# A change to a kernel

A Trainium2 kernel in Tile. Each change is traced through the code before it is run; then its result is given, and at the end why.

## The inputs

From the reference program:

~~~python
D_MODEL = 1024
BATCH = 1
SEQ = 128
DEPTH = 2
DEC_BATCH = 1
DEC_SEQ = 256
PAST_LEN = 128
GRID_W = 64
N_S5_LAYERS = (DEPTH + 1) // 2
N_RET_LAYERS = DEPTH // 2
S5_WIDTH = D_MODEL // 2
CONV_WIDTH = D_MODEL - S5_WIDTH
S5_GROUP_CH = 16
S5_GROUPS = S5_WIDTH // S5_GROUP_CH
S5_STATE = 64
CONV_K = 3
HY_IN = S5_WIDTH + 3 * CONV_WIDTH
HY_MIX = S5_WIDTH + CONV_WIDTH
RET_HEADS = 8
RET_DK = D_MODEL // RET_HEADS
RET_DV = 2 * RET_DK
RET_QK = RET_HEADS * RET_DK
RET_V = RET_HEADS * RET_DV
RET_IN = 2 * RET_QK + 2 * RET_V
RET_CHUNK = 128
ROPE_BASE = 10000.0
MLP_HIDDEN = 4 * D_MODEL
N_MOD = 6
EPS = 1e-6
kernel_name = 'hybrid_s5_conv_retention_diffusion_step'
F32 = jnp.float32
~~~

The reference program's inputs, by name, type and shape:

~~~text
x_prompt: float32 [1, 128, 1024]
x_sample: float32 [1, 256, 1024]
state_s5_re: float32 [1, 1, 2, 32, 64]
state_s5_im: float32 [1, 1, 2, 32, 64]
state_ret: float32 [1, 1, 2, 8, 128, 256]
c: float32 [1, 1024]
c_ctx: float32 [1024]
norm1_w: float32 [2, 1024]
norm2_w: float32 [2, 1024]
ada_w: float32 [2, 1024, 6144]
ada_b: float32 [2, 6144]
hy_in_w: float32 [1, 1024, 2048]
hy_out_w: float32 [1, 1024, 1024]
s5_lam_re: float32 [1, 2, 32, 64]
s5_lam_im: float32 [1, 2, 32, 64]
s5_log_step: float32 [1, 2, 32]
s5_b_re: float32 [1, 2, 32, 64, 16]
s5_b_im: float32 [1, 2, 32, 64, 16]
s5_c_re: float32 [1, 2, 32, 16, 64]
s5_c_im: float32 [1, 2, 32, 16, 64]
s5_d: float32 [1, 512]
s5_glu_w: float32 [1, 512, 512]
s5_glu_b: float32 [1, 512]
conv_w: float32 [1, 3, 512]
conv_b: float32 [1, 512]
ret_in_w: float32 [1, 1024, 6144]
ret_out_w: float32 [1, 2048, 1024]
ret_gamma_logit: float32 [1, 2, 8]
ret_gn_w: float32 [1, 2048]
mlp_w1: float32 [2, 1024, 4096]
mlp_w2: float32 [2, 4096, 1024]
final_norm_w: float32 [1024]
~~~

## The kernel

This version passes the check below. Parts that the changes do not touch are left out, as marked.

~~~python
import math
from contextlib import ExitStack, nullcontext
import numpy as np
import concourse.bass as bass
import concourse.tile as tile
from concourse import mybir
F32 = mybir.dt.float32
F32R = mybir.dt.float32r
I32 = mybir.dt.int32
AF = mybir.ActivationFunctionType
ALU = mybir.AluOpType
MUL, ADD, SUB = ALU.mult, ALU.add, ALU.subtract
D = 1024
T = 384
NH = 8
DK = 128
DV = 256
EPS = 1e-6
RS = -1.0 / 8192
MAGIC = 12582912.0
LN2_HI = 0.693359375
LN2_LO = -2.12194440e-4
TWO_PI = 2.0 * math.pi
# ... lines 24 to 26 left out
STATE = 64
SEG = 32 * STATE
import itertools
STREAMS = (("ada0", 16), ("u", 4), ("conv", 12), ("ada1", 24), ("glu", 2), ("hyo", 8),
           ("mlp0", 64), ("rin", 48), ("rout", 16), ("mlp1", 64))
def sub_ap(t, offset, dims, p0=0, pn=128):
    base = t[p0:p0 + pn]
    ap0 = list(base.ap)[0]
    return bass.AP(tensor=base.tensor, offset=base.offset + offset, ap=[list(ap0)] + dims)
def drain(g):
    while True:
        try:
            next(g)
        except StopIteration as e:
            return e.value
def turns(a, b):
    while True:
        next(b, None)
        try:
            yield next(a)
        except StopIteration as e:
            for _ in b:
                pass
            return e.value
class Trunk:
    def __init__(self, tc, a, o, es, dbg=None):
        self.tc, self.nc, self.a, self.o, self.es, self.dbg = tc, tc.nc, a, o, es, dbg or {}
        pool = lambda **k: es.enter_context(tc.tile_pool(**k))
# ... lines 55 to 57 left out
        self.ps = pool(name="ps", bufs=1, space=bass.MemoryType.PSUM)
        self.at = {}
# ... lines 60 to 66 left out
    def name(self, s):
        self.uid += 1
        return f"{s}_{self.uid}"
    def ct(self, shape, dt=F32, nm="c"):
        n = self.name(nm)
        return self.cst.tile(shape, dt, name=n, tag=n)
    def unit(self, dt=F32, nm="u", tag="t", width=T):
        tag = tag if tag in self.ubufs else "u"
        return self.up.tile([128, T], dt, name=self.name(nm), tag=tag, bufs=self.ubufs[tag])[:, :width]
    def bank(self, tag="mm"):
        return self.ps.tile([128, 512], F32, name=self.name(tag), tag=tag,
                            bufs={"mm": 4, "aux": 3, "ada": 1}[tag])
    def dump(self, nm, ap):
        if nm in self.dbg:
            self.nc.sync.dma_start(self.dbg[nm], ap)
    @staticmethod
    def lat(t):
        return t.rearrange("p (b c) -> p b c", b=3)[:, 0::2, :]
    @staticmethod
    def lat2(t):
        return t.rearrange("p (b c) -> p b c", b=2)
    @property
    def halves(self):
        return (1, self.lat), (0, lambda t: t[:, 128:256])
    def wraw(self, stream, pool=None, nb=3):
        w = (pool or self.wp).tile([128, 1024], F32, name=self.name("w"), tag="w", bufs=nb)
        self.nc.sync.dma_start(w, self.a["wts"][self.at[stream]])
        self.at[stream] += 1
        return w
    def wchunk(self, stream, k, lo="dve", **kw):
        return self.wsplit(self.wraw(stream), k, lo, **kw)
    def wsplit(self, w, k, lo, pin=lambda i: i):
        nc = self.nc
        hi = self.wp.tile([128, 1024], F32R, name=self.name("wh"), tag="wh", bufs=2)
        lw = self.wp.tile([128, 1024], F32R, name=self.name("wl"), tag="wl", bufs=2)
        pin(nc.scalar.activation(hi, w, AF.Copy))
        (nc.gpsimd if lo == "pool" else nc.vector).tensor_sub(lw, w, hi.bitcast(F32))
        r = lambda t: t.rearrange("p (k n) -> p k n", k=k)
        return r(hi), r(lw)
    def whi(self, w):
        hi = self.wp.tile([128, 1024], F32R, name=self.name("wh"), tag="wh", bufs=2)
        self.nc.scalar.activation(hi, w, AF.Copy)
        return hi
    def wlo(self, w, hi, k):
        lw = self.wp.tile([128, 1024], F32R, name=self.name("wl"), tag="wl", bufs=2)
        self.nc.vector.tensor_sub(lw, w, hi.bitcast(F32))
        r = lambda t: t.rearrange("p (k n) -> p k n", k=k)
        return r(hi), r(lw)
    def mm3(self, out, wh, wl, xh, xl, start, stop):
        mm = self.nc.tensor.matmul
        mm(out, wh, xh, start=start, stop=False)
        mm(out, wh, xl, start=False, stop=False)
        mm(out, wl, xh, start=False, stop=stop)
    def split(self, t, lo="dve", tag="h"):
        hi, lw = self.unit(F32R, "hi", tag), self.unit(F32R, "lo", tag)
        self.nc.scalar.activation(hi, t, AF.Copy)
        (self.nc.vector if lo == "dve" else self.nc.gpsimd).tensor_sub(lw, t, hi.bitcast(F32))
        return hi, lw
    def dense_k_outer(self, stream, hs, order, lo="dve"):
        outs = [self.bank() for _ in range(4)]
        self.k_outer_part(stream, outs, hs, order, True, True, lo)
        return outs
    def k_outer_part(self, stream, outs, hs, order, first, last, lo="dve"):
        for _ in self.k_outer_gen(stream, outs, hs, order, first, last, lo):
            pass
    def k_outer_gen(self, stream, outs, hs, order, first, last, lo="dve", width=T):
        for c in range(len(order) // 2):
            wh, wl = self.wchunk(stream, 2, lo)
            for i in range(2):
                kc = order[2 * c + i]
                xh, xl = hs(kc)
                for n in range(4):
                    s = slice(128 * n, 128 * n + 128)
                    self.mm3(outs[n][:, :width], wh[:, i, s], wl[:, i, s], xh, xl,
                             first and c == 0 and i == 0, last and c == len(order) // 2 - 1 and i == 1)
                    yield 0.5
    def dense_tile(self, stream, hs, order, lo="dve", bank="mm", width=T):
        return drain(self.dense_tile_gen(stream, hs, order, lo, None, bank, width))
    def dense_tile_gen(self, stream, hs, order, lo="dve", first=None, bank="mm", width=T):
        out = self.bank(bank)
        n = len(order)
        for c in range(n // 8):
            wh, wl = first or self.wchunk(stream, 8, "pool" if lo == "both" and c % 2 else lo)
            for i in range(8):
                j = 8 * c + i
                xh, xl = hs(order[j])
                self.mm3(out[:, :width], wh[:, i], wl[:, i], xh, xl, j == 0, j == n - 1)
                yield 0.5
        return out
    def fill(self, us):
        self.credit += us
        while self.credit > 0 and self.bg is not None:
            try:
                self.credit -= next(self.bg)
            except StopIteration:
                self.bg = None
    def ada_gen(self, stream, targets, pool, nb, bank="ada"):
        nc = self.nc
        ps = self.bank(bank)
        for c in range(4):
            w = self.wraw(stream, pool, nb).rearrange("p (k j n) -> p k j n", k=2, j=4)
            for k in range(2):
                for j in range(4):
                    nc.tensor.matmul(ps[32 * j:32 * j + 32, :128], self.sct[:, 2 * c + k, :], w[:, k, j],
                                     start=c + k == 0, stop=c + k == 4, tile_position=(0, 32 * j))
            if c == 3:
                ev = self.cst.tile([128, 128], F32, name=self.name("adaev"), tag="adaev", bufs=2)
                nc.scalar.activation(ev, ps[:, :128], AF.Copy)
            yield 0.5
        yield 0.0
        m, fc = targets
        o = self.mod[:, 0, m, fc]
        col = ps[:, 128:256].rearrange("p (j c) -> p j c", j=4)
        b = self.ada_b[:, 0, m, fc]
        shape = [128, 4, 32]
        if len(o.shape) == 4:
            col = col.rearrange("p (m k) c -> p m k c", m=2)
            shape = [128, 2, 2, 32]
        nc.tensor.matmul(col, self.ident, b[..., None].to_broadcast(shape), start=True, stop=False)
        nc.tensor.matmul(ps[:, 128:256], ev, self.ident, start=False, stop=True)
        nc.scalar.copy(o, col[..., :2])
        yield 0.4
    ADA_REST = [(0, 5)] + [(1, m) for m in range(6)]
    def ada_dve(self, n):
        nc = self.nc
        for _ in range(n):
# ... lines 193 to 200 left out
            for cnd in range(2):
                junk = self.ap.tile([128, 1024], F32, name=self.name("junk"), tag="junk", bufs=1)
# ... lines 203 to 208 left out
    def ada_to(self, n):
        while self.ada_next < n:
            self.ada_dve(1)
            for m, l, k, wi in ((24, 1, 1, 2), (48, 1, 4, 3)):
                if self.ada_next == m:
                    self.ada_gain(l, k, wi)
    def ada_gain(self, l, m, wi, fcs=slice(0, 8)):
        nc = self.nc
        s = self.mod[:, l, m, fcs]
        n = s.shape[1]
        nc.vector.scalar_tensor_tensor(s, s, 1.0, self.nw[:, wi, fcs][:, :, None].to_broadcast([128, n, 2]),
                                       op0=ADD, op1=MUL)
# ... lines 221 to 225 left out
        for _ in range(3):
# ... lines 227 to 233 left out
    def rsqrt3(self, v, between=lambda: None):
        st = lambda nm, dt: self.cst.tile([128, 3], dt, name=self.name(nm), tag=nm, bufs=2)
        return self.rsqrt(v, st("rsq_i", I32), st("rsq_t", F32), between)
    def ssq(self, kc, x):
        nc = self.nc
        if kc == 0:
            self.acc = self.xp.tile([128, T], F32, name=self.name("acc"), tag="acc", bufs=1)
            nc.scalar.activation(self.acc, x, AF.Square)
            return
        q = self.xp.tile([128, T], F32, name=self.name("sq"), tag="sq", bufs=2)
        nc.scalar.activation(q, x, AF.Square)
        nc.vector.tensor_add(self.acc, self.acc, q)
    def norm_columns(self, between=lambda: None):
        st = self.square_sums(self.acc)
        between()
        return self.rsqrt3(self.mean(st), between)
    def square_sums(self, q):
        st = self.bank("aux")
        for b in range(3):
            self.nc.tensor.matmul(st[:, b:b + 1], q[:, 128 * b:128 * b + 128], self.ones[:, 0:1],
                                  start=True, stop=True)
        return st[:, :3]
    def mean(self, st):
        v = self.cst.tile([128, 3], F32, name=self.name("rsv"), tag="rsv", bufs=2)
        self.nc.vector.tensor_scalar(v, st, 1.0 / D, EPS, op0=MUL, op1=ADD)
        return v
    def spread(self, y):
        bc = self.bank("aux")
        for b in range(3):
            self.spread_block(y, b, bc)
        return bc[:, :T]
    def spread_block(self, y, b, bc):
        self.nc.tensor.matmul(bc[:, 128 * b:128 * b + 128], y[:, b:b + 1].to_broadcast([128, 128]),
                              self.ident, start=True, stop=True)
    def make_hi(self, kc, x, rs, l, msh, msc, hi):
        nc = self.nc
        sh, sc = self.mod[:, l, msh, kc], self.mod[:, l, msc, kc]
        for c, w in self.halves:
            nc.vector.scalar_tensor_tensor(w(x), w(x), sc[:, c:c + 1], w(rs), op0=MUL, op1=MUL)
            nc.scalar.activation(w(hi), w(x), AF.Identity, bias=sh[:, c:c + 1])
    def make_lo(self, kc, x, l, msh, hi, lw):
        sh = self.mod[:, l, msh, kc]
        for c, w in self.halves:
            self.nc.vector.scalar_tensor_tensor(w(lw), w(x), sh[:, c:c + 1], w(hi).bitcast(F32), op0=ADD, op1=SUB)
    def modulate(self, kc, l, msh, msc, t, pin=lambda i: i):
        sh, sc = self.mod[:, l, msh, kc], self.mod[:, l, msc, kc]
        for c, w in self.halves:
            pin(self.nc.scalar.activation(w(t), w(t), AF.Identity, bias=sh[:, c:c + 1], scale=sc[:, c:c + 1]))
    def hsplit(self, t, act):
        n = t.shape[1]
        nc = self.nc
        hi, lw = (self.hp.tile([128, T + 2], F32R, name=self.name("h"), tag="h", bufs=18)[:, :n] for _ in range(2))
        if act:
            nc.scalar.activation(hi, t, AF.Copy)
        else:
            nc.vector.tensor_copy(hi, t)
        nc.vector.tensor_sub(lw, t, hi.bitcast(F32))
        return hi, lw
    def first_group(self, stream, l, msh, msc):
        nc = self.nc
        xs = []
        for k in range(8):
            t = self.hp.tile([128, T + 2], F32, name=self.name("pre"), tag="pre", bufs=2)
# ... lines 297 to 303 left out
        with self.tc.manual_schedule(engines={mybir.EngineType.PE}):
            for i, _ in enumerate(self.k_outer_gen(stream, outs, lambda k: xs[k], list(range(8)), True, True,
# ... lines 306 to 308 left out
                if i == 15:
                    rs = self.hp.tile([128, T], F32, name=self.name("rs"), tag="rs", bufs=1)
                    nc.scalar.copy(rs, self.spread(cols))
            outs.append(self.dense_tile(stream, lambda k: xs[k], list(range(8)), bank="aux", width=T + 2))
        return outs, rs, xs
    def normed(self, rs, l, msh, msc):
        hs = []
        for k in range(8):
            t = self.unit(nm="t")
            self.nc.vector.tensor_mul(t, self.x[k], rs)
            self.modulate(k, l, msh, msc, t, self.tc.keep_in_program_order)
            hs.append(self.hsplit(t, k % 2))
        return hs
    def apply_norm(self, ps, rs, func):
        nc = self.nc
        b = self.cst.tile([128, 2], F32, name=self.name("nb"), tag="nb", bufs=2)
        nc.scalar.copy(b, ps[:, T:T + 2])
        t = self.unit(nm="t")
        nc.vector.tensor_mul(t, ps[:, :T], rs)
        nc.scalar.activation(self.lat(t), self.lat(t), func, bias=b[:, 1:2])
        nc.scalar.activation(t[:, 128:256], t[:, 128:256], func, bias=b[:, 0:1])
        return t
    def residual(self, kc, ps, l, mg):
# ... lines 332 to 334 left out
        q = self.xp.tile([128, T], F32, name=self.name("sq"), tag="sq", bufs=2) if kc == 7 else None
# ... lines 336 to 342 left out
        else:
            self.ssq(kc, x)
    def exp(self, pool, x, n):
        return drain(self.exp_gen(pool, x, n))
    def exp_gen(self, pool, x, n):
        nc = self.nc
        v = nc.vector
        mk = lambda dt=F32: pool.tile([128, n], dt, name=self.name("ex"), tag="ex_i" if dt == I32 else "ex", bufs=4)
# ... lines 351 to 395 left out
    def load_x(self, alloc):
        xs = []
        for k in range(8):
            xs.append(alloc(k))
            self.nc.sync.dma_start(xs[k], self.a["xt"][k])
        return xs
    def ada_pool(self, es):
        nc = self.nc
        self.ap = p = es.enter_context(self.tc.tile_pool(name="ada", bufs=1))
        self.ada_w = lambda: p.tile([128, 1024], F32, name=self.name("aw"), tag="aw", bufs=2)
        self.scr = self.ap.tile([128, 2, D], F32, name=self.name("scr"), tag="scr")
        for i in range(2):
            nc.sync.dma_start(self.scr[:, i], self.a["condr"][i:i + 1].to_broadcast([128, D]))
        nc.scalar.activation(self.scr, self.scr, AF.Silu)
    def hybrid(self):
        nc, tc, a = self.nc, self.tc, self.a
        v, g = nc.vector, nc.gpsimd
        with ExitStack() as es:
            pool = lambda **k: es.enter_context(tc.tile_pool(**k))
            self.ubufs = {"u": 18}
            self.up = pool(name="uA", bufs=1)
            sp = pool(name="s5", bufs=1)
            st = lambda shape, nm, p=sp: p.tile(shape, F32, name=nm, tag=nm)
            z = self.s5 = {}
            z["U4"] = st([128, 16, 96], "U4")
            z["M"] = st([128, 16, 4, 32], "M")
# ... lines 422 to 425 left out
            z["cpp"] = tc.tile_pool(name="cp", bufs=1, side="right")
            z["CP"] = st([128, 2, 32, 4, 2, 16], "CP", z["cpp"].__enter__())
            z["apc"] = st([128, 2, 4, 4, 2, 4], "apc")
            rp = pool(name="run", bufs=1)
            pp = tc.tile_pool(name="prep", bufs=1)
            z["pp"] = pp.__enter__()
            z["B"] = st([128, 2, 32, 16], "B", z["pp"])
            wdp = tc.tile_pool(name="wd", bufs=1)
            z["wdp"] = wdp.__enter__()
            z["lag"] = st([128, 2, 4, 2, 16], "lag", z["pp"])
            E = mybir.EngineType
            with tc.manual_schedule(engines={E.PE, E.DVE, E.Activation, E.Pool, E.SP}):
# ... lines 438 to 440 left out
                z["sxp"] = tc.tile_pool(name="sx", bufs=1, side="right")
                X = z["X"] = st([128, 97, 2, 2, 16], "X", z["sxp"].__enter__())
                g.tensor_copy(X[:, 0].rearrange("p r d q -> p d r q"), z["H0"])
                g.memset(X[:, 32], 0.0)
                z["app"] = tc.tile_pool(name="ada1", bufs=1, side="right")
                z["ap"] = z["app"].__enter__()
                us = [self.s5_rows(rp, t) for t in range(4)]
                self.s5_chunks(0, us)
                self.s5_chunks(1, us)
                lk, out = self.tr_gen(), self.outputs_gen(rp)
                for t in range(4):
                    for u in range(4):
                        self.s5_in(t, u)
                        self.fill(0.25)
                        if t == 2 and u == 3:
                            nc.scalar.mul(z["C"][:, 1], z["C"][:, 1], -1.0)
                            next(lk)
                        if u == 1 and t < 2:
                            self.s5_chunks(t + 2, us)
                self.s5_tables(0)
            es.enter_context(tc.manual_schedule(engines={E.PE}))
            self.scan_start()
            for k in range(63):
                self.scan_step(k)
                if k < 10:
                    next(lk, None)
                    next(lk, None)
                    self.fill(0.6)
                    if k == 9:
                        for _ in lk:
                            pass
                        pp.__exit__(None, None, None)
                        z["rp2"] = pool(name="run2", bufs=1)
                        z["xt"] = st([128, 4, 2, 2, 4, 96], "XT", pool(name="xt", bufs=1))
                        z["adag"] = self.ada_all()
                else:
                    self.fill(1.0)
                if k % 4 == 0:
                    next(out, None)
                if k == 31:
                    self.scan_final()
                if k in (35, 39, 43, 47):
                    self.s5_order((k - 35) // 4, 0, 64)
            for t in range(4):
                self.s5_order(t, 64, 96)
            self.dump("X", X)
            self.hybrid_rest(hs, rp, es)
    def outputs_gen(self, rp):
        for t in range(4):
            yield from self.s5_outputs(rp, t)
    def first_products(self, z, rp):
        nc, tc, a = self.nc, self.tc, self.a
        v, g = nc.vector, nc.gpsimd
        with tc.tile_pool(name="ada0", bufs=1, side="right") as ap:
            ts = self.load_x(lambda k: self.unit(nm="x"))
            s5 = self.s5_powers()
            step = lambda: next(s5, None)
            flat = [z[n].rearrange(r) for n, r in (("U4", "p a b -> p (a b)"), ("M", "p a b c -> p (a b c)"))]
            sq = lambda i: flat[i % 2][:, T * (i // 2):T * (i // 2) + T]
# ... lines 500 to 504 left out
            uo = [self.bank() for _ in range(4)]
            ada = [self.ada_gen("ada0", (slice(0, 2), slice(2 * p, 2 * p + 2)), ap, 5,
                                ("ada", "aux")[p % 2]) for p in range(4)]
            rs = self.xp.tile([128, T], F32, name="rs0", tag="acc", bufs=1)
            wb = self.bank("aux")
            def warm(n):
                for _ in range(n):
                    nc.tensor.matmul(wb[:, :128], self.ident, self.ident, start=True, stop=True)
            def chunks(p, n):
                for _ in range(n):
                    next(ada[p])
            def shift(p):
                drain(ada[p])
                self.ada_gain(0, 1, 0, slice(2 * p, 2 * p + 2))
            def modulate(p):
                for k in (2 * p, 2 * p + 1):
                    self.modulate(k, 0, 0, 1, ts[k])
                    hs.append((self.unit(F32R), self.unit(F32R)))
                    nc.scalar.activation(hs[k][0], ts[k], AF.Copy)
            def lows(p):
                for k in (2 * p, 2 * p + 1):
                    v.tensor_sub(hs[k][1], ts[k], hs[k][0].bitcast(F32))
            def u(k):
                wh, wl = wu[k // 2]
                for n in range(4):
                    s = slice(128 * n, 128 * n + 128)
                    self.mm3(uo[n][:, :T], wh[:, k % 2, s], wl[:, k % 2, s], hs[k][0], hs[k][1], k == 0, k == 7)
            drain(s5)
            nc.sync.dma_start(z["B"], a["s5b"])
            drain(self.s5_gain())
            self.s5_higher()
            warm(4)
            for k in range(8):
                for b in range(3):
                    nc.tensor.matmul(uo[b][:, :1], sq(k)[:, 128 * b:128 * b + 128], self.ones[:, 0:1],
                                     start=k == 0, stop=k == 7)
            var = self.cst.tile([128, 3], F32, name="rsv0", tag="rsv", bufs=2)
            for b in range(3):
                v.tensor_scalar(var[:, b:b + 1], uo[b][:, :1], 1.0 / D, EPS, op0=MUL, op1=ADD)
            cols = self.rsqrt3(var)
            chunks(0, 4)
            bc = self.spread(cols)
            nc.scalar.copy(rs, bc)
# ... lines 548 to 554 left out
            tr = self.s5_trs(0)
            next(tr)
            modulate(0)
            self.s5_dup(0, 2)
# ... lines 559 to 561 left out
            lows(0)
            next(tr)
            chunks(1, 1)
            wu.append(self.wlo(raw[0], wh, 2))
            raw.append(self.wraw("u"))
            for k in range(2, 8):
                v.tensor_mul(ts[k], ts[k], rs)
            for p in range(4):
                if p:
                    for i in range(4):
                        self.s5_dup(p, i)
                    tr = self.s5_trs(p)
                    next(tr)
                if p < 3:
                    shift(p + 1)
                u(2 * p)
                if p:
                    next(tr)
                if p < 3:
                    modulate(p + 1)
                    wh = self.whi(raw[p + 1])
                    pre = self.s5_pre(p + 1)
                    next(pre)
                else:
                    wh = self.whi(w)
                    self.s5_tables(1)
                u(2 * p + 1)
                next(tr)
                if p < 3:
                    drain(pre)
                    lows(p + 1)
                    wu.append(self.wlo(raw[p + 1], wh, 2))
                else:
                    z["first"] = self.wlo(w, wh, 8)
                if p == 0:
                    nc.sync.dma_start(z["C"], a["s5c"])
                if p < 2:
                    chunks(p + 2, 4)
                    raw.append(self.wraw("u"))
                elif p == 2:
                    w = self.wraw("conv")
                    nc.sync.dma_start(z["H0"], a["s5h0"])
                for _ in tr:
                    pass
            z["uo"] = uo
        return hs
    def tr_gen(self):
        for t in range(4):
            yield from self.s5_lk(t)
    def s5_powers(self):
        nc, z = self.nc, self.s5
        v = nc.vector
        pp = z["pp"]
        z["sm"] = sm = lambda n=32: pp.tile([128, n], F32, name=self.name("sp"), tag=f"sp{n}", bufs=20 if n == 32 else 3)
        lr, li = self.lam_re, self.lam_im
        ls, den, t0 = sm(), sm(), sm()
        v.tensor_copy(ls, self.lstep)
        yield
        def size():
            v.tensor_mul(den, lr, lr)
            yield
            v.tensor_mul(t0, li, li)
            yield
            v.tensor_add(den, den, t0)
            yield
            v.reciprocal(den, den)
            yield
        dt = yield from turns(self.exp_gen(pp, ls, 32), size())
        la, th, k, sn = sm(), sm(64), sm(), sm(64)
        v.tensor_mul(th[:, :32], li, dt)
# ... lines 632 to 634 left out
        def angle():
# ... lines 636 to 648 left out
            yield
        mag = yield from turns(self.exp_gen(pp, la, 32), angle())
        z["pw"] = pw = pp.tile([128, 2, 4, 32], F32, name="pw", tag="pw")
        z["f"] = f = sm(64)
# ... lines 653 to 664 left out
    def s5_higher(self):
        nc, z = self.nc, self.s5
        pw, sm = z["pw"], z["sm"]
        g = nc.vector
        for i, (a, b) in ((2, (1, 0)), (3, (1, 1))):
            (ar, ai), (br, bi) = ((pw[:, 0, n], pw[:, 1, n]) for n in (a, b))
            t1, t2, t3, t4 = (sm() for _ in range(4))
            for o, x, y in ((t1, ar, br), (t2, ai, bi), (t3, ar, bi), (t4, ai, br)):
                g.tensor_mul(o, x, y)
            g.tensor_sub(pw[:, 0, i], t1, t2)
            g.tensor_add(pw[:, 1, i], t3, t4)
    def s5_gain(self):
        nc, z = self.nc, self.s5
        v, g = nc.vector, nc.gpsimd
        B, f = z["B"], z["f"]
        bcj = lambda x, n: x[:, None, :, None].to_broadcast([128, n, 32, 16])
        P1, P2 = (z["pp"].tile([128, 2, 32, 16], F32, name=f"W{i}", tag=f"wsp{i + 2}") for i in (0, 1))
        v.tensor_mul(P2, B, bcj(f[:, 32:], 2))
        v.tensor_mul(P1, B, bcj(f[:, :32], 2))
        yield
        v.tensor_sub(B[:, 0], P1[:, 0], P2[:, 1])
        v.tensor_add(B[:, 1], P1[:, 1], P2[:, 0])
        yield
    def s5_tables(self, i):
        nc, z = self.nc, self.s5
        A = z["A"]
        pv = z["pw"].rearrange("p r k (t d q) -> p r k t d q", t=4, d=2)
        if i == 0:
            for r in range(2):
                nc.scalar.copy(z["apc"][:, r, :, :, 0, :], pv[:, r, :, :, 0, :])
                nc.scalar.copy(z["apc"][:, r, :, :, 1, :], pv[:, r, ::-1, :, 1, :])
            return
        for d in range(2):
            for o in range(2):
                for r in range(2):
                    w = A[:, o, :, r, d].rearrange("p s (t q) -> p s t q", t=4)
                    src = pv[:, o ^ r, 3, :, d, :][:, None].to_broadcast([128, 2, 4, 4])
                    nc.scalar.mul(w, src, -1.0 if r > o else 1.0)
    def s5_pre(self, t):
        nc, z = self.nc, self.s5
        v = nc.vector
        pp, B, pw = z["pp"], z["B"], z["pw"]
        z["W", t] = w = pp.tile([128, 2, 8, 4, 16], F32, name=f"wsp{t}", tag=f"wsp{t}")
        j = slice(8 * t, 8 * t + 8)
        nc.scalar.copy(w[:, :, :, 0], B[:, :, j])
        for r, (op, pairs) in enumerate(((SUB, ((0, 0), (1, 1))), (ADD, ((0, 1), (1, 0))))):
            pr = [pp.tile([128, 8, 3, 16], F32, name=self.name("pq"), tag=f"pq{i}", bufs=2) for i in range(2)]
# ... lines 712 to 717 left out
    def s5_w(self, t, d, r, q):
        w = self.s5["W", t][:, r, 4 * d + q]
        return w if d else w[:, ::-1]
    def s5_dup(self, t, u):
        nc, z = self.nc, self.s5
        d, r = divmod(u, 2)
        z["wd", u] = wd = z["wdp"].tile([128, 4, 4, 2, 16], F32, name=self.name("wd"), tag="wd", bufs=5)
        w = z["W", t][:, r, 4 * d:4 * d + 4]
        if d == 0:
            w = w[:, :, ::-1]
        for g in range(2):
            nc.scalar.mul(wd[:, :, :, g], w, self.half[:, g:g + 1])
    def s5_trs(self, t):
        nc, z = self.nc, self.s5
        for u in range(4):
            ps = self.bank("aux")
            wd = z["wd", u]
            for q in range(4):
# ... lines 736 to 743 left out
    def s5_rows(self, rp, t):
        x = rp.tile([128, T], F32, name=self.name("uc"), tag="t", bufs=4)
        (self.nc.vector.tensor_copy if t % 2 else self.nc.scalar.copy)(
            x.rearrange("p (s c) -> p s c", s=4), self.s5["uo"][t][:, :T].rearrange("p (c s) -> p s c", s=4))
        return x
    def s5_chunks(self, t, us):
        nc, z = self.nc, self.s5
        ps = self.bank("aux")
        for q in range(4):
            for s in range(4):
                nc.tensor.matmul(ps[32 * s:32 * s + 32, 96 * q:96 * q + 96], self.ident[:, 32 * q:32 * q + 32],
                                 us[t][:, 96 * s:96 * s + 96], start=True, stop=True, tile_position=(0, 32 * s))
        (nc.vector.tensor_copy if t % 2 else nc.scalar.copy)(
            z["U4"][:, 4 * t:4 * t + 4].rearrange("p q c -> p (q c)"), ps[:, :T])
    def s5_order(self, t, a, b):
        X, o = self.s5["X"], self.s5["xt"][:, t]
        q = slice(4 * t, 4 * t + 4)
        r = lambda x: x.rearrange("p c r q -> p r q c")
        pin = self.tc.keep_in_program_order
        pin(self.nc.scalar.copy(o[:, :, 0, :, a:b], r(X[:, a:b, :, 0, q])))
        pin((self.nc.vector.tensor_copy if b == 96 else self.nc.scalar.copy)(
            o[:, :, 1, :, 96 - b:96 - a], r(X[:, b - 1:a - 1 if a else None:-1, :, 1, q])))
    def s5_in(self, t, u):
        nc, z = self.nc, self.s5
        d, r = divmod(u, 2)
        ws = z["ws", t, u]
        ps = self.bank("aux")
        for q in range(4):
            nc.tensor.matmul(ps[:, 96 * q:96 * q + 96], ws[:, q], z["U4"][:, 4 * t + q], start=True, stop=True)
# ... lines 773 to 776 left out
        seg = src.rearrange("p q (s c) -> p q s c", s=3)
        q = slice(4 * t, 4 * t + 4)
        X = z["X"][:, :, r, d, q]
        copy(X[:, 1:].rearrange("p (s c) q -> p q s c", s=3)[:, :, :, :31], seg[:, :, :, :31])
        copy(X[:, 64::32].rearrange("p s q -> p q s"), seg[:, :, :2, 31])
    def s5_lk(self, t):
        nc, z = self.nc, self.s5
        pp = z["pp"]
        cb = pp.tile([128, 2, 8, 2, 16], F32, name=self.name("Cb"), tag="Cb", bufs=2)
        for g in range(2):
            nc.scalar.mul(cb[:, :, :, g], z["C"][:, :, 8 * t:8 * t + 8], self.half[:, g:g + 1])
        dg = pp.tile([128, 32], F32, name=self.name("dg"), tag="dg", bufs=2)
        nc.scalar.mul(dg, self.eye4, self.s5_d[:, t:t + 1])
        yield
        ps = self.bank("aux")
        for d in range(2):
            for r in range(2):
# ... lines 794 to 803 left out
        flat = lambda d, s: lag[:, d, s].rearrange("p g c -> p (g c)")
        mp = self.bank("aux")
        for tau in range(4):
            for i in range(3):
# ... lines 808 to 816 left out
    def s5_outputs(self, pool, t):
        nc, z = self.nc, self.s5
        g = nc.gpsimd
        C, CP, apc = z["C"], z["CP"], z["apc"]
        j = slice(8 * t, 8 * t + 8)
        av = lambda r: apc[:, r, :, t].rearrange("p k d q -> p (d q) k")[:, :, :, None].to_broadcast([128, 8, 4, 16])
        cv = lambda r: C[:, r, j][:, :, None, :].to_broadcast([128, 8, 4, 16])
        for r in range(2):
            z1, z2 = (pool.tile([128, 8, 4, 16], F32, name=self.name("Z"), tag=f"Z{i}", bufs=2 - i) for i in range(2))
# ... lines 826 to 831 left out
    def scan_start(self):
        z = self.s5
        b = self.bank("aux")
        z["Ap"], z["p"] = b[:, :256], b[:, 256:]
        self.nc.scalar.copy(z["Ap"], z["A"].rearrange("p o s r d q -> p (o s r d q)"))
    def scan_step(self, k):
        z, v = self.s5, self.nc.vector
        X, A, p = z["X"], z["Ap"], z["p"]
        if k < 32:
# ... lines 841 to 854 left out
    def scan_final(self):
        z = self.s5
        self.nc.scalar.copy(z["fin"], z["X"][:, 96].rearrange("p r d q -> p d r q"))
        self.nc.sync.dma_start(self.o["s5"], z["fin"])
    def conv(self, rp, i, cg, vv, bg):
        nc = self.nc
        g = nc.gpsimd
        cv = rp.tile([128, 388], F32, name=self.name("cv"), tag="cv", bufs=1)
# ... lines 863 to 866 left out
        tp = [rp.tile([128, 386], F32, name=self.name("tp"), tag=f"tp{w}", bufs=1) for w in range(3)]
# ... lines 868 to 876 left out
    def conv_gen(self, hs, rp):
        nc, z = self.nc, self.s5
        h = lambda k: hs[k]
        z["adag"] = None
        self.rb = {"b": 8, "t": 4}
        z["bt"] = bt = []
        unit = lambda dt=F32, tag="t": (rp if tag == "t" else z["rp2"]).tile(
            [128, T], dt, name=self.name("cvb"), tag=tag, bufs=self.rb[tag])
        count = [0.0]
        def ada():
            if z["adag"] is not None:
                count[0] += 1
                if count[0] % 2 == 0:
                    return next(z["adag"], 0.0)
            return 0.0
        for i in range(4):
            parts = []
            for w in range(3):
                n = 3 * i + w
                g = self.dense_tile_gen("conv", h, list(range(8)), "dve" if n == 1 else "pool",
                                        z.pop("first", None))
                ps = None
                while ps is None:
                    try:
                        yield next(g)
                    except StopIteration as e:
                        ps = e.value
                    yield ada()
                u = unit()
                nc.scalar.copy(u, ps[:, :T])
                parts.append(u)
            self.conv(z["rp2"], i, *parts)
            hi, lw = unit(F32R, "b"), unit(F32R, "b")
            nc.scalar.activation(hi, parts[0], AF.Copy)
            nc.gpsimd.tensor_sub(lw, parts[0], hi.bitcast(F32))
            bt.append((hi, lw))
        z["order"] = order = [4, 5, 6, 7, 0, 1, 2, 3]
        z["outs"] = outs = [self.bank() for _ in range(4)]
        for c in self.k_outer_gen("hyo", outs, lambda k: bt[k - 4], order[:4], True, False):
            yield c
            yield ada()
        for c in z["adag"]:
            yield c
    def ada_all(self):
        for m in (2, 3, 4):
            for f in range(0, 8, 4):
                yield from self.ada_gen("ada1", (m, slice(f, f + 4)), self.s5["ap"], 3,
                                        "aux" if f else "ada")
    def hybrid_rest(self, hs, rp, es):
        nc, tc, a, z = self.nc, self.tc, self.a, self.s5
        v, g = nc.vector, nc.gpsimd
        CP, U4, M = z["CP"], z["U4"], z["M"]
        ua, ub = self.up, {"u": 18}
        rb = self.rb
        zs = []
        self.up, self.ubufs = ua, ub
        for t in range(4):
            y = self.bank("aux")
            for tau in range(4):
                for i in range(5):
                    for q in range(4):
                        jp = 4 * t + q
                        if i == 0:
# ... lines 940 to 954 left out
        bt, outs, order = z["bt"], z["outs"], z["order"]
        for _ in z["adag"]:
            pass
        self.ada_gain(0, 4, 1)
        z["app"].__exit__(None, None, None)
        z["sxp"].__exit__(None, None, None)
        z["cpp"].__exit__(None, None, None)
        px = self.es.enter_context(tc.tile_pool(name="x", bufs=1, side="right"))
        self.hp = px
        self.xall = px.tile([128, 8, T], F32, name="x", tag="x")
        self.x = self.load_x(lambda k: self.xall[:, k])
        at = []
        for c in range(2):
            wh, wl = self.wchunk("glu", 4)
            for n in range(2):
                i = 2 * c + n
                ps = self.bank("aux")[:, :T]
                s = slice(128 * n, 128 * n + 128)
                for k in range(4):
                    self.mm3(ps, wh[:, k, s], wl[:, k, s], zs[k][1], zs[k][2], k == 0, k == 3)
# ... lines 975 to 984 left out
        mix = lambda k: at[k] if k < 4 else bt[k - 4]
        self.k_outer_part("hyo", outs, mix, order[4:], False, True, "pool")
        for i in range(4):
            self.residual(i, outs[i][:, :T], 0, 2)
        for i in range(4, 8):
            self.residual(i, self.dense_tile("hyo", mix, order, "pool" if i % 2 else "dve")[:, :T], 0, 2)
        for k in range(8):
            self.dump(f"x1_{k}", self.x[k])
    def mlp(self, l, ada, ada2):
        nc, tc = self.nc, self.tc
        v = nc.vector
        with tc.tile_pool(name=f"mlp{l}", bufs=1) as up:
# ... lines 997 to 1001 left out
            def act(r):
                nc.scalar.activation(r, r, AF.Square)
                hid.append(self.split(r, tag="g"))
                ada()
            for ps in outs:
                act(self.apply_norm(ps, rs, AF.Relu))
            for n in range(27):
                if l == 0 and n == 4:
                    self.lg = self.log_gamma(self.ap)
                act(self.apply_norm(self.dense_tile(f"mlp{l}", h, K8, width=T + 2), rs, AF.Relu))
            self.ada_to(8 if l == 0 else 56)
# ... lines 1013 to 1023 left out
    def log_gamma(self, p):
        v = self.nc.vector
        mk = lambda nm: p.tile([128, 16], F32, name=nm, tag=nm)
# ... lines 1027 to 1040 left out
    def retention(self, ada):
# ... lines 1042 to 1044 left out
        with ExitStack() as es:
            up = es.enter_context(tc.tile_pool(name="ret", bufs=1))
# ... lines 1047 to 1050 left out
            with tc.tile_pool(name="heads", bufs=1) as hp:
                os_, sq_st, ts = self.heads(hp, outs, rs, hs, es, ada)
            ahead = len(ts)
            self.up = es.enter_context(tc.tile_pool(name="mixed", bufs=1))
            n8 = lambda nm, dt=F32: self.up.tile([8, T], dt, name=self.name(nm), tag=nm, bufs=1)
# ... lines 1056 to 1061 left out
            one = self.up.tile([8, 8], F32R, name="one", tag="one")
# ... lines 1063 to 1065 left out
            for i in range(16):
# ... lines 1067 to 1069 left out
                if e == 0:
                    bc = self.bank("aux")
                    row = one[:, hd:hd + 1].to_broadcast([8, 128])
                    nc.tensor.matmul(bc[:, :T], row, rh, start=True, stop=False)
# ... lines 1074 to 1078 left out
                self.dump(f"w{i}", t)
                ada()
            wt = lambda k: ws[k]
            for n in range(2):
# ... lines 1083 to 1087 left out
    def gate(self, hs, step=lambda: None):
        ps = None
        g = self.dense_tile_gen("rin", lambda k: hs[k], list(range(8)))
        while ps is None:
            try:
                next(g)
                step()
            except StopIteration as e:
                ps = e.value
        t = self.unit(nm="sg")
        self.nc.scalar.activation(t, ps[:, :T], AF.Silu)
        return t
    def heads(self, up, outs, rs, hs, es, ada):
# ... lines 1101 to 1104 left out
        rot = up.tile([128, 512], F32, name="rot", tag="v", bufs=2).rearrange("p (i c) -> p i c", i=2)
        nc.sync.dma_start(rot, a["rot"])
        dst = up.tile([128, 6, 128], F32, name="dst", tag="dst")
        nc.sync.dma_start(dst, a["dist"])
        qd = up.tile([128, 2, 256], F32, name="qd", tag="qd")
        nc.sync.dma_start(qd, a["qdist"])
        kd = up.tile([128, 2, 8], F32, name="kd", tag="kd")
# ... lines 1112 to 1115 left out
        def rotary(ps, scale):
            r = self.unit(nm="qk", tag="u")
            w = up.tile([128, 384], F32, name=self.name("sw"), tag="dm", bufs=2)[:, :256]
            for b in range(4):
                src = ps[32 * (b ^ 1):32 * (b ^ 1) + 32, :T]
                nc.scalar.activation(self.lat2(w[32 * b:32 * b + 32]), self.lat(src), AF.Copy, scale=scale)
            nc.scalar.activation(r[:, 128:256], ps[:, 128:256], AF.Copy, scale=scale)
            v.scalar_tensor_tensor(self.lat(r), self.lat(ps[:, :T]), scale, self.lat2(rot[:, 0]),
                                   op0=MUL, op1=MUL)
            v.tensor_mul(w, w, rot[:, 1])
            v.tensor_add(self.lat(r), self.lat(r), self.lat2(w))
            return r
        qs, ks = [], []
        for ps in outs:
            qs.append(rotary(self.apply_norm(ps, rs, AF.Identity), DK ** -0.5))
        for i in range(3):
            qs.append(rotary(self.dense_tile("rin", h, K8), DK ** -0.5))
            ada()
        for _ in range(8):
            ks.append(rotary(self.dense_tile("rin", h, K8), 1.0))
            ada()
        es.enter_context(tc.manual_schedule(engines={mybir.EngineType.PE}))
        sq_st = self.bank("ada")
        sel = up.tile([128, 64], F32R, name="sel", tag="sel")
        z = self.unit(nm="z", width=64)
# ... lines 1141 to 1144 left out
        def step():
            if heads:
                try:
                    next(heads[0])
                    heads.append(heads.pop(0))
                except StopIteration:
                    heads.pop(0)
        for grp in range(4):
            pv = [self.bank() for _ in range(3)]
            for c in range(4):
                wh, wl = self.wchunk("rin", 2)
                for b in range(3):
                    s = slice(128 * b, 128 * b + 128)
                    for i in range(2):
                        k = 2 * c + i
# ... lines 1160 to 1163 left out
            for b in range(3):
                if b == 1:
                    vt.append(up.tile([128, 512], F32, name=self.name("v"), tag="v", bufs=2))
                    nc.scalar.copy(vt[1], pv[1])
                    continue
                vt.append([up.tile([128, 512], F32R, name=self.name("v2"), tag="v2", bufs=8) for _ in range(2)])
# ... lines 1170 to 1173 left out
            for hd in (2 * grp, 2 * grp + 1):
                s = slice(256 * (hd % 2), 256 * (hd % 2) + 256)
                heads.append(self.attend(up, hd, qs[hd], ks[hd], vt, s, lg, kd, dst, qd, sq_st, sel))
        ts = [self.gate(hs, step) for _ in range(5)]
# ... lines 1178 to 1180 left out
    def attend(self, up, hd, q, k, vt, vs, lg, kd, dst, qd, sq_st, sel):
# ... lines 1182 to 1185 left out
        tl = lambda n, nm, bufs=2, dt=F32: up.tile([128, n], dt, name=self.name(nm), tag=nm, bufs=bufs)
        lat, lat2 = self.lat, self.lat2
        def halve(x, nm):
            n = 512 if nm == "s0" else 256
            hi, lo = tl(n, nm + "h", dt=F32R), tl(n, nm + "l", dt=F32R)
            view = lat2 if len(x.shape) == 3 else lambda t: t
            nc.scalar.activation(view(hi), x, AF.Copy)
            (v if nm in ("q0", "q1") else g).tensor_sub(view(lo), x, view(hi).bitcast(F32))
            return hi, lo
# ... lines 1195 to 1213 left out
        yield
        sc, ob = self.bank("aux"), [self.bank("aux")]
        for J in range(2):
            s = slice(128 * J, 128 * J + 128)
            self.mm3(sc[:, 256 * J:256 * J + 256], kh[:, s], kl[:, s], qh, ql, True, True)
        mm(ob[0][:, T:], k[:, 128:256], q[:, 128:256], start=True, stop=True)
# ... lines 1220 to 1233 left out
        for _ in range(3):
            yield
        acc = self.unit(nm="oq", tag="t")
        for e, o in enumerate((q, k)):
            s = slice(vs.start + 128 * e, vs.start + 128 * e + 128)
            if e:
                ob.append(self.bank("aux"))
            ps = ob[e]
            for d in range(2):
                t = slice(256 * d + 128 * e, 256 * d + 128 * e + 128)
                self.mm3(lat(ps[:, :T]), s0[0][:, t], s0[1][:, t], *qf[d], d == 0, False)
            for J in range(2):
# ... lines 1246 to 1266 left out
        for _ in range(2):
# ... lines 1268 to 1271 left out
    def run(self):
# ... lines 1273 to 1275 left out
        self.ada_pool(self.es)
        def ada(first, last, calls):
            n = [0]
            def f():
                n[0] += 1
                self.ada_to(min(last, first + (last - first) * n[0] // calls))
            return f
# ... lines 1283 to 1300 left out
    def last_residual(self, kc, ps, l, mg):
        nc = self.nc
        g, x = self.mod[:, l, mg, kc], self.x[kc]
        q = self.xp.tile([128, T], F32, name=self.name("sq"), tag="sq", bufs=2)
        v = self.mean(self.square_sums(self.acc))
        for c, w in reversed(self.halves):
            nc.vector.scalar_tensor_tensor(w(x), w(ps), g[:, c:c + 1], w(x), op0=MUL, op1=ADD)
            nc.scalar.activation(w(q), w(x), AF.Square)
        nc.vector.scalar_tensor_tensor(v, self.square_sums(q), 1.0 / D, v, op0=MUL, op1=ADD)
        self.last_sums = v
def body(tc, a, o, dbg=None):
    with ExitStack() as es:
        Trunk(tc, a, o, es, dbg).run()
# ... lines 1314 to 1334 left out
def layouts(i):
# ... lines 1336 to 1350 left out
    def k_outer(st, w, cols, order):
        w = kn(w)[:, :, cols]
        for p in range(len(order) // 2):
            streams[st].append(np.stack([w[order[2 * p]], w[order[2 * p + 1]]], 1).reshape(128, 1024))
    def tiles(st, w, n, order):
        w = kn(w)[:, :, 128 * n:128 * n + 128]
        for p in range(len(order) // 8):
            streams[st].append(w[order[8 * p:8 * p + 8]].transpose(1, 0, 2).reshape(128, 1024))
    K8 = list(range(8))
    ada = i["ada_w"]
    hin = i["hy_in_w"][0]
    def ada_cols(ks, w):
        w = kn(w)
        for p in range(4):
            ks.append(w[2 * p:2 * p + 2].transpose(1, 0, 2).reshape(128, 1024))
# ... lines 1366 to 1420 left out
    def states(v):
        v = v.reshape((2, 4, 4, 2, 64) + v.shape[3:])
        return v.transpose((3, 4, 1, 0, 2) + tuple(range(5, v.ndim))).reshape((128, 32) + v.shape[5:])
# ... lines 1424 to 1427 left out
    small[:, 290:322] = np.tile(np.eye(32, dtype=f), (4, 1))
# ... lines 1429 to 1438 left out
_OUTS = {"yt": (8, 128, T), "s5": (128, 2, 2, 16), "ret": (2, NH, 128, DV)}
def kernel(**inputs):
# ... lines 1441 to 1444 left out
    a = {k: nc.dram_tensor(k, v.shape, mybir.dt.from_np(v.dtype), kind="ExternalInput").ap()
         for k, v in arrays.items()}
    o = {k: nc.dram_tensor(k, s, F32, kind="ExternalOutput").ap() for k, s in _OUTS.items()}
# ... lines 1448 to 1453 left out
    s5 = np.asarray(r["s5"]).reshape(2, 64, 2, 2, 16).transpose(3, 2, 4, 0, 1).reshape(2, 1, 1, 2, 32, 64)
# ... lines 1455 to 1458 left out
~~~

## The check

Each version is built for the chip and then run in the instruction-level simulator with its race detector on. The run must end, and the outputs must be finite and agree with the reference within bounds. A version can fail by a data race, a semaphore race, a deadlock, NaN or inf, wrong values, a read of memory that it has not written, or a refusal by the build. The simulator fills memory that was never written with NaN and refuses most reads of bytes that still belong to an earlier tile. Tile gives a tile its slot at its first write; tiles of one tag take their slots in the order in which the code first writes them, while other ready work may be reordered; a deadlock over slots is found when the kernel is built. The race detector takes semaphore waits and drains, with what follows from them, as order. Queue order serves between TensorE's matmuls and transposes, except in the row-tile case below; on another engine it does not order a compute instruction's write after an earlier compute instruction's read, whatever the distance. It also counts as data races, when nothing orders them, two engines on one PSUM bank and 32-partition quadrant, reads included; two matmuls from different row tiles of one tiling mode into one bank and quadrant; and two Pool instructions in which different Q7 cores both read or both write the same 16 partitions, the cores being counted from each operand's start partition. A wait on an engine's compute instruction covers its earlier compute instructions. Most reads of SBUF or PSUM bytes last written under another tensor's name are refused, padding included.

## Change 1, to the kernel above

~~~diff
--- before.py
+++ after.py
@@ -472,7 +472,7 @@
                         pp.__exit__(None, None, None)
                         z["rp2"] = pool(name="run2", bufs=1)
                         z["xt"] = st([128, 4, 2, 2, 4, 96], "XT", pool(name="xt", bufs=1))
-                        z["adag"] = self.ada_all()
+                        z["adag"] = self.ada_all(z["ap"], 6 - self.ada1, 3, ("ada", "aux"))
                 else:
                     self.fill(1.0)
                 if k % 4 == 0:
@@ -529,6 +529,9 @@
                 for n in range(4):
                     s = slice(128 * n, 128 * n + 128)
                     self.mm3(uo[n][:, :T], wh[:, k % 2, s], wl[:, k % 2, s], hs[k][0], hs[k][1], k == 0, k == 7)
+            self.ada1 = 0
+            early = self.ada_all(ap, 3, 5, ("ada", "ada"))
+            more = lambda: next(early, None)
             drain(s5)
             nc.sync.dma_start(z["B"], a["s5b"])
             drain(self.s5_gain())
@@ -577,6 +580,7 @@
                 u(2 * p)
                 if p:
                     next(tr)
+                    more()
                 if p < 3:
                     modulate(p + 1)
                     wh = self.whi(raw[p + 1])
@@ -587,6 +591,8 @@
                     self.s5_tables(1)
                 u(2 * p + 1)
                 next(tr)
+                if p:
+                    more()
                 if p < 3:
                     drain(pre)
                     lows(p + 1)
@@ -602,7 +608,12 @@
                     w = self.wraw("conv")
                     nc.sync.dma_start(z["H0"], a["s5h0"])
                 for _ in tr:
-                    pass
+                    if p:
+                        more()
+                if p:
+                    more()
+            for _ in early:
+                pass
             z["uo"] = uo
         return hs
     def tr_gen(self):
@@ -917,11 +928,11 @@
             yield ada()
         for c in z["adag"]:
             yield c
-    def ada_all(self):
-        for m in (2, 3, 4):
-            for f in range(0, 8, 4):
-                yield from self.ada_gen("ada1", (m, slice(f, f + 4)), self.s5["ap"], 3,
-                                        "aux" if f else "ada")
+    def ada_all(self, pool, n, nb, banks):
+        for i in range(self.ada1, self.ada1 + n):
+            self.ada1 += 1
+            m, f = 2 + i // 2, 4 * (i % 2)
+            yield from self.ada_gen("ada1", (m, slice(f, f + 4)), pool, nb, banks[i % 2])
     def hybrid_rest(self, hs, rp, es):
         nc, tc, a, z = self.nc, self.tc, self.a, self.s5
         v, g = nc.vector, nc.gpsimd
~~~

### Trace

1. Hunks in order.
   - Hunk 1: the k == 9 call becomes `self.ada_all(z["ap"], 6 - self.ada1, 3, ("ada", "aux"))`.
   - Hunk 2: `self.ada1 = 0`, and a lazy generator `early` on pool `ap`, n = 3, nb = 5, bank tag `ada` for all three.
   - Hunk 3: `more()` after the `next(tr)` that follows `u(2 * p)`, for p ≥ 1.
   - Hunk 4: `more()` after the next `next(tr)`, for p ≥ 1.
   - Hunk 5: `more()` per remaining `tr` yield and once more at the turn's end, for p ≥ 1; then `early` is drained.
   - Hunk 6: `ada_all` takes pool, count, nb and banks, and computes m and f from i. Touched: stream `ada1`, tags `w` and `adaev`, PSUM tags `ada` and `aux`, and `self.mod[:, 0, 2..4]`.

2. Is the index arithmetic right when the body is lazy? `early` starts at its first `more()`. `range(self.ada1, self.ada1 + n)` is then range(0, 3), fixed before the increments. The trips give i=0: m=2, f=0; i=1: m=2, f=4; i=2: m=3, f=0. After the drain `self.ada1` is 3. At k == 9 the argument `6 - self.ada1` is evaluated at once as 3, and the body later takes range(3, 6): (3,4), (4,0), (4,4). The old nested loops gave the same six pairs in the same order.

3. Does the weight stream stay aligned? `wraw` takes `self.a["wts"][self.at[stream]]` and adds one. Each `ada_gen` reads 4 chunks, so early takes 12 and later 12, which makes the 24 of `("ada1", 24)`. The two generators never overlap, because `for _ in early` ends before `first_products` returns. Chunk and target still match.

4. The `ada` tag has one buffer. Who holds it? `ada[0]` and `ada[2]` use `ada`; `ada[1]` and `ada[3]` use `aux`. `ada[2]` opens in `chunks(p + 2, 4)` at p = 0. At p = 1, `shift(p + 1)` runs `drain(ada[2])`, including `nc.scalar.copy(o, col[..., :2])`. Only after that, and after `u(2)` and `next(tr)`, does the first `more()` ask for the bank. `ada[3]` opens later in that turn, on `aux`. The three early groups run one after another, so each bank request follows the last read of the previous one. No open holder is later in the code.

5. Could start flags from an interleaved group clear another's bits? The early chunks write `ps[32*j:32*j+32, :128]` in the `ada` bank. Between them stand `u(...)` into `mm` banks, trs into `aux`, and `ada[3]` in `aux`. The Trainium skill's PSUM page limits a start's clearing to the written bank and quadrants, so distinct banks keep groups apart. Inside one group, start is c + k == 0, true only for c=0, k=0; the four j matmuls are in four different quadrants. The second use at columns 128:256 starts after `ev` was copied from columns 0:128, and Tile orders the ACT read and the TensorE write on that bank. All these tiles have row position 0, so the row-tile rule does not arise.

6. The `adaev` tag has 2 buffers, and this is the tightest place. At p = 1: two `more()` calls give c = 0, 1 of group 0. `chunks(3, 4)` then writes the ev of `ada[3]`, which is read only at `shift(3)` at p = 2. The rest of `tr` follows, then one more call. The yield in `s5_trs` is in lines left out. If it yields three times, all three are taken by the explicit `next(tr)` calls, so none remains, making 3 calls in the turn. Group 0 then stands at c = 2 with its ev not yet written: one live ev tile in two slots.

7. Continuing that count: at p = 2 `shift(3)` reads the ev of `ada[3]` first. Its three calls then give c = 3 of group 0 with its ev, the 0.0 yield and the final part. At p = 3: c = 0, 1, 2 of group 1. The rest of group 1 and group 2 are drained at the end. Under a finer yield, group 1's ev could come before `shift(3)`; group 0's ev would already be read and its slot free. The count rests on unseen lines.

8. Tag `w` in `ap`: bufs stays 5, as in the `ada0` calls, so no space is added. Each DMA into a reused slot waits for matmuls earlier in the code. Are the engines in program order here? The `manual_schedule` block names PE, DVE, Activation, Pool and SP; the call of `first_products` is in lines left out, but it supplies the `hs` used after that block. Waits on earlier code cannot form a cycle.

9. Does pool `ap` outlive its tiles? `for _ in early:` is indented as the body of `with tc.tile_pool(name="ada0", ...)`, so every DMA, matmul and release is issued before exit. The later half uses `z["ap"]`, entered after `first_products` and left in `hybrid_rest` after `for _ in z["adag"]`.

10. Operands and producers. `self.sct`, `self.ident` and `self.ada_b` are read by the `ada0` generators before `early` starts. Integer m gives o of shape [128, 4, 2], which meets `col[..., :2]`; the four-dimensional branch is not taken. `mod` entries 2 to 4 are written earlier than before. The printed readers are `ada_gain(0, 4, 1)`, `residual(..., 0, 2)` and the MLP's modulation, all later. The printed writes of `shift` go to entries 0 and 1 only.

11. Later phase: the first adag group now takes `aux` rather than `ada`. `for _ in lk` has ended before adag exists, and `scan_start` holds one `aux` of three. Adag holds one and one stays free for `y`. The `conv_gen` path makes fewer adag steps, so conv work comes earlier in PE order. Before k = 9 adag is None as before, so the first use of `z["rp2"]` is not moved ahead of its creation. After that, bt still has 8 tiles in 8 buffers, and the four `mm` banks for `outs` come after each conv bank's copy. PE work waiting on Pool or ACT conversions does not feed back into the scan in the printed lines.

12. Weighing: indices, stream order, banks and pool lifetimes agree. The riskiest new access is the early group's opening of the single `ada` bank amid the `ada0` groups; it is closed by `drain(ada[p])` in `shift`, reached with p = 2 before the first `more()`. The other risk, two `adaev` slots against `ada[3]`'s delayed read, closes with three yields in `s5_trs`, which the printed lines do not show. The forecast is a pass.

Verdict before the run: it passes the check (chance of passing: 86 in 100).

### Result

The version passed the check.

## Why change 1 passed

A near version deadlocked:

~~~text
DeadlockException: Deadlock detected!
Tile ada_101_572 (needed by I-575, InstMatmult from kernel.py::170) is waiting for a slot of tag 'ada' of pool 'ps' (bufs=1); all of that tag's slots are held by ada_93_521.
Tile w_125_710 (needed by I-711, InstDMACopy from kernel.py::93) is waiting for a slot of tag 'w' of pool 'ada0' (bufs=5); all of that tag's slots are held by w_102_573, w_109_623, w_118_670, w_123_690, w_124_700.
If the tiles on a line above must be live at the same time, raise bufs= for their tag or give some of them another tag.
  line 1458, in kernel: with tile.TileContext(nc, schedule_with_timeline_sim=True) as tc:
~~~

From that version to this one:

~~~diff
--- before.py
+++ after.py
@@ -611,5 +611,6 @@
                     if p:
                         more()
-                more()
+                if p:
+                    more()
             for _ in early:
                 pass
~~~

The weak point is the `ada` tag of pool `ps`, which has one buffer. At p = 0, `chunks(p + 2, 4)` advances `ada[2]` through its four chunks. That generator keeps its bank for the later `col` matmuls and `nc.scalar.copy(o, col[..., :2])`, which run only when `shift(2)` drains it at p = 1.

The early groups also use `("ada", "ada")`. In this version every `more()` stands under `if p:`, so the first one comes at p = 1, after `shift(p + 1)`, `u(2 * p)` and `next(tr)`. The last reader of `ada[2]` is by then earlier in the code.

The near version had a bare `more()` at the end of the turn. At p = 0 it started the first early group while `ada[2]` still held the bank. The message says that `ada_101_572`, needed by I-575, an `InstMatmult`, waits for the slot held by `ada_93_521`; these are likely the early bank and that of `ada[2]`. The release lies behind the blocked matmul in code order. The `w` line of the message is likely a consequence: `ada0`'s five slots are held by weight tiles whose matmuls stand behind the blocked one. They cannot all be early ones: a group loads four and names its `adaev` tile right after the fourth, while `w_123`, `w_124` and `w_125` have consecutive numbers. Those three are likely chunks of `ada[3]` from `chunks(3, 4)`, after three early ones, and `w_125_710` waits.

The rule comes from the check's statement and the message: tiles of one tag take slots in the code's order of first writes, and the build reports a slot deadlock.

The trace in hindsight. The forecast was right. Step 4 decided it, for the right cause: `drain(ada[2])` precedes the first `more()`, and later early groups follow one another.

Steps 6 and 7 recount correctly if `s5_trs` yields three times, but that number rests on left-out lines. The call of `first_products` in step 8 and the MLP's modulation named among "printed readers" in step 10 also rest on lines left out. The pass settles the `adaev` doubt, the early writes of `mod` and the later `aux` use for the simulator's run, without showing the yield count. A chip run is not run.

To carry over. When a new generator takes a tile of a one-buffer tag inside a loop that also advances another generator on that tag, check for each trip, the first above all, that the holder's last reader stands earlier in the code than the newcomer's first write.
